# A change to a kernel

A Trainium2 kernel in raw Bass. Each change is traced through the code before it is run; then its result is given, and at the end why.

## The inputs

From the reference program:

~~~python
D_MODEL = 1024
BATCH = 1
SEQ = 256
DEPTH = 2
EPS = 1e-5
HEAD_DIM = 64
SSD_HEADS = 8
SSD_WIDTH = SSD_HEADS * HEAD_DIM
SSD_GROUPS = 2
SSD_STATE = 128
SSD_CHUNK = 128
CONV_K = 4
XBC_WIDTH = SSD_WIDTH + 2 * SSD_GROUPS * SSD_STATE
MOBA_HEADS = 4
MOBA_WIDTH = MOBA_HEADS * HEAD_DIM
MOBA_BLOCK = 256
MOBA_TOPK = 3
MOBA_QBLOCK = 64
SWA_HEADS = 4
SWA_KV_HEADS = 2
SWA_WIDTH = SWA_HEADS * HEAD_DIM
SWA_KV_WIDTH = SWA_KV_HEADS * HEAD_DIM
SWA_WINDOW = 128
SWA_BLOCK = 128
MIX_WIDTH = SSD_WIDTH + MOBA_WIDTH + SWA_WIDTH
N_IN = SSD_WIDTH + XBC_WIDTH + SSD_HEADS + 3 * MOBA_WIDTH + SWA_WIDTH + 2 * SWA_KV_WIDTH
PEER_HEADS = 8
PEER_TOPK = 16
PEER_NKEYS = 128
PEER_EXPERTS = PEER_NKEYS * PEER_NKEYS
PEER_DKEY = 256
PEER_HALF = PEER_DKEY // 2
PEER_CHUNK = 128
NSA_HEADS = 8
NSA_HEAD_DIM = 64
NSA_KV_HEADS = 2
NSA_GROUP = NSA_HEADS // NSA_KV_HEADS
NSA_WIDTH = NSA_HEADS * NSA_HEAD_DIM
KV_WIDTH = NSA_KV_HEADS * NSA_HEAD_DIM
CMP_LEN = 32
CMP_STRIDE = 16
def setup_inputs(seed=0):
    out = dict(first_inputs(seed))
    for name, value in second_inputs(seed + 1).items():
        if name != "x":
            out[name + "_2"] = value
    return out
def setup_inputs(seed=0):
    import zlib
    import numpy as np
    out = dict(_drawn_inputs(seed))
    spreads = {}
    factors = {'norm2_g': 2.884,
     'conv_b': 4.935,
     'ssd_norm_g': 3.953,
     'moba_norm_g': 4.514,
     'swa_sinks': 3.444,
     'swa_norm_g': 4.372,
     'ffn1_pre_g_2': 2.911,
     'ffn1_post_g_2': 3.714,
     'nsa_out_g_2': 3.427,
     'ret_gn_g_2': 6.096,
     'mix_post_g_2': 3.098,
     'xa_pre_g_2': 3.483,
     'xa_post_g_2': 3.343,
     'ffn2_pre_g_2': 5.3,
     'ffn2_post_g_2': 7.359}
    for name, (base, spread) in spreads.items():
        noise = np.random.default_rng([zlib.crc32(name.encode()), seed]).standard_normal(out[name].shape)
        drawn = base * np.exp(spread * noise) if base else spread * noise
        out[name] = __import__('jax').numpy.asarray(drawn.astype(out[name].dtype))
    for name, factor in factors.items():
        out[name] = (out[name] * factor).astype(out[name].dtype)
    return out
~~~

## The kernel

This version passes the check below. Parts that the changes do not touch are left out, as marked.

~~~python
from contextlib import ExitStack
import concourse.bass as bass
import numpy as np
from concourse import mybir
F32 = mybir.dt.float32
F32R = mybir.dt.float32r
BF16 = mybir.dt.bfloat16
U32 = mybir.dt.uint32
ALU = mybir.AluOpType
ACT = mybir.ActivationFunctionType
AX = mybir.AxisListType
P = 128
DEPTH = 2
D = 1024
T = 256
TT = T // P
KC = D // P
# ... lines 18 to 24 stand in the diff
HD = 64
SSD_H = 8
# ... lines 27 to 34 left out
LEAD = 2 * CHOOSE
POOLED = 11
# ... lines 37 to 47 stand in the diff
FC = D_FF // P
NSA_H, NSA_G = 8, 2
# ... lines 50 to 54 left out
C_ID, C_STRICT, C_KEEP, C_CAUS, C_BAND, C_IOTA, C_END = np.cumsum([0, 128, 128, 384, 256, 384, 128]).tolist()
R1 = dict(zip(["n1", "n2", "ssd", "moba", "swa", "dtb", "alog", "dsk", "sink", "end"],
# ... lines 57 to 74 left out
    def fill(self, name, n, bank=None, times=1, parts=0, of=None, last=None, start=0):
# ... lines 76 to 93 left out
def plan_first(before=None):
# ... lines 95 to 98 left out
        p.tile("ada", len(ADA_FRONT))
# ... lines 100 to 108 left out
    def late(*tiles):
        for j in tiles if not before else ():
            p.fill("late", 1, start=j)
# ... lines 112 to 131 left out
    p.fill("sPT", ATT_H)
    p.fill("sO", 1)
# ... lines 134 to 144 stand in the diff
    p.fill("U", 1, bank=0, times=TURNS, parts=1)
    p.fill("U", 1, bank=1, times=TURNS, parts=1, start=1)
    if before:
        p.fill("Ux0", 1, bank=1, times=TURNS - AHEAD, parts=1)
    for n, (layer, t, u) in enumerate(expert_order()):
# ... lines 150 to 224 left out
        self.plan, self.l, self.part = plan, l, part
        self.bf, self.be, self.tl, self.tu = banks_filled, banks_emptied, tiles_landed, tiles_used
        self.ps, self.ring = ps, ring
    def bank(self, name, i=0):
        return self.ps[:, self.plan.fills[name, i][0], :]
# ... lines 230 to 235 left out
    def filled(self, name, i=0, it=0):
        if (name, i) in self.plan.last_part:
            return self.part(self.plan, self.l, *self.plan.last_part[name, i]).done()
        b, _, n = self.plan.fills[name, i]
        return self.bf[b], self.l * self.plan.fill_count[b] + it + (self.plan.fill_base[b] + n + 1)
    def emptied(self, name, i=0, it=0):
        b, n = self._use(name, i, it)
        return self.be[b], n + 2
    def fill_sem(self, name, i=0):
        return self.bf[self.plan.fills[name, i][0]]
    def empty_sem(self, name, i=0):
        return self.be[self.plan.fills[name, i][0]]
# ... lines 248 to 252 left out
    def landed(self, name, i):
        s, n = self._tile(name, i)
        return self.tl[s], 16 * n + 16
# ... lines 256 to 262 left out
    def slot_over(self, slot):
        tiles = [key for key in self.plan.tiles if self._tile(*key)[0] == slot]
        return self.tu[slot], len(tiles) + 1
# ... lines 266 to 272 left out
    def landed(self):
        return self.sems["landed"][self.r], 16 * self.turn + 16
    def raw_free(self):
        return self.sems["lower_ready"], self._count(0)
# ... lines 277 to 294 left out
def two_mixers_and_peer_then_nsa_retention_memory(nc, a, out, gates_dram, mem_dram, ada_dram):
    firsts = [plan_first()]
# ... lines 297 to 299 left out
    with ctx:
        def sb(name, n, dt=F32):
            return ctx.enter_context(nc.sbuf_tensor(name, [P, n], dt))
        def sem(name):
            return ctx.enter_context(nc.semaphore(name))
        ring_at = -(-nc.sbuf_base // 32) * 32
        ring = ctx.enter_context(nc.sbuf_tensor("weights", [P, RING, TILE], F32))
# ... lines 307 to 309 left out
        scr = sb("scr", 6144)
        mod_at = -(-nc.sbuf_base // 32) * 32
        mod = sb("mod", 6 * D)
# ... lines 313 to 315 left out
        h_all = h[:, :, :].rearrange("p a n -> p (a n)")
        hT_at = -(-nc.sbuf_base // 32) * 32
        hT = ctx.enter_context(nc.sbuf_tensor("hT", [P, KC, T], F32))
        cst = sb("cst", C_END)
        rowp = sb("rowp", R1["end"])
        colp = sb("colp", K2["end"])
        st = sb("stats", 384)
        diag = ctx.enter_context(nc.sbuf_tensor("diag", [P, TT, P], F32))
# ... lines 324 to 328 left out
        raw_landed = [sem(f"raw{r}_landed") for r in range(4)]
# ... lines 330 to 336 left out
        piece_sems = {"landed": raw_landed, "upper_ready": upper_ready, "upper_used": upper_used,
                      "lower_ready": lower_ready, "parts_done": parts_done}
        signals = {}
        def S(name):
            if name not in signals:
                signals[name] = sem(name)
            return signals[name]
        def expert_part(l, it, n):
            return Part(it + (firsts[l].turn_base + firsts[l].turns - TURNS), n, piece_sems)
        def part(plan, l, name, i, after=0):
            return Part(l * plan.turns + plan.turn_base, plan.parts[name, i] + after, piece_sems)
        def at(plan, l):
            return At(plan, l, banks_filled, banks_emptied, tiles_landed, tiles_used, ps, ring, part)
        ident = cst[:, C_ID:C_ID + P]
        strict = cst[:, C_STRICT:C_STRICT + P]
        keep = cst[:, C_KEEP:C_KEEP + 384]
        tri, tri_ones, ones = keep[:, 0:P], keep[:, 0:2 * P], keep[:, P:2 * P]
# ... lines 354 to 357 left out
        def view(buf, at_, n, pat=None, **kw):
# ... lines 359 to 372 left out
        xs = view(scr, 0, 1024, "p (a n) -> p a n", a=TT)
        xdt = view(scr, 1024, 1024, "p (a n) -> p a n", a=TT)
        Aseg = view(scr, 2048, 768, "p (b n) -> p b n", b=2)
# ... lines 376 to 385 stand in the diff
            return view(*(((scr, 3328), (scr, 3840), (scr, 4352), (scr, 4864), (scr, 5376), (work, 14888),
                           (work, 15400))[j]), NBLK)
# ... lines 388 to 417 left out
        raw = ring[:, 0:2, :].rearrange("p s (r n) -> p (s r) n", r=2)
# ... lines 419 to 422 left out
        hT_up = hT1_span[:, step:step + KC, :]
        hT1 = hT_up, hT1_span[:, 0:KC, :]
# ... lines 425 to 474 left out
        SS, RR, RS = st[:, 0:8], st[:, 8:16], st[:, 16:24]
        EPS1_COL, EPS2_COL = st[:, 320:321], st[:, 321:322]
        unscaled_eps = st[:, 324:326]
        def stat(i, n):
# ... lines 479 to 486 stand in the diff
            def load(k, name, i, src):
                sp.wait_ge(*k.slot_free(name, i))
                sp.dma_start(k.tile(name, i), src).then_inc(k.land_sem(name, i), 16)
            def load_raw(plan, l, src):
                for (name, i), n in plan.parts.items():
                    e = part(plan, l, name, i)
                    sp.wait_ge(*e.raw_free())
                    sp.dma_start(raw[:, e.r, :], src[bass.ds(l, 1), n].rearrange("o p n -> p (o n)"))\
                        .then_inc(raw_landed[e.r], 16)
# ... lines 496 to 504 stand in the diff
            def load_late(s):
                if s >= LATE_BUFS:
                    sp.wait_ge(S("late_used"), s - LATE_BUFS + 1)
                sp.dma_start(late_sub(s), a["ada_l"][s]).then_inc(late_landed[s % LATE_BUFS], 16)
# ... lines 509 to 520 stand in the diff
                    for s in range(*(late_loads[n] if l == 0 and n in late_loads else (0, 0))):
                        load_late(s)
                def spill(n):
                    for j in range(2):
                        sp.wait_ge(*k.emptied("G", j, 2 * n + 1))
                    sp.dma_start(gates_dram[n], gates_out[n % 2]).then_inc(gates_spilled[n % 2], 16)
# ... lines 527 to 535 left out
                def load_ada(s):
# ... lines 537 to 542 left out
                        sp.dma_start(ada_bias_row[0:1, :], a["ada_b"][1:2, tile * NBLK:(tile + 1) * NBLK])\
                            .then_inc(S("ada_bias_in"), 16)
                    if s >= 4:
                        sp.wait_ge(S("ada_used"), s - 3)
                    sp.dma_start(ada_sub(s), a["ada_s"][s]).then_inc(ada_landed[s % 4], 16)
                def keep_row(tile):
                    sp.wait_ge(*k.emptied("row", tile))
                    for b in range(2):
                        c = tile * NBLK + b * (NBLK // 2)
                        sp.dma_start(ada_dram[0:1, c:c + NBLK // 2], ada_row[b]).then_inc(ada_kept[b], 16)
                for n, (layer, t, u) in enumerate(expert_order()):
# ... lines 554 to 562 stand in the diff
                                load_ada(s)
# ... lines 564 to 606 left out
        def _(pe):
# ... lines 608 to 612 left out
            def transposes(k, name, src, signal, value, busy=0, banks=range(4)):
                if busy:
                    keep_busy(k, name, busy)
                for t in range(TT):
                    pe.wait_ge(S(signal), value + (t + 1))
                    pe.sem_inc(S("held"), 1)
                    for i in banks:
                        if t == 0:
                            pe.wait_ge(*k.free(name, i))
                        for e in range(2):
                            c = 2 * i + e
                            m = nc.tensor.transpose(k.bank(name, i)[:, (2 * e + t) * P:(2 * e + t + 1) * P],
                                                    src[:, t, c * P:(c + 1) * P], ident)
                        if t == TT - 1:
                            m.then_inc(k.fill_sem(name, i), 1)
            def scaled_transposes(k, name, value, busy=0, src=x, signal="diag"):
                if busy:
                    keep_busy(k, name, busy)
                for t in range(TT):
                    pe.wait_ge(S(signal), value + (t + 1))
                    pe.sem_inc(S("held"), 1)
                    for i in range(4):
                        if t == 0:
                            pe.wait_ge(*k.free(name, i))
                        for e in range(2):
                            c = 2 * i + e
                            m = mm(k.bank(name, i)[:, (2 * e + t) * P:(2 * e + t + 1) * P],
                                   src[:, t, c * P:(c + 1) * P], diag[:, t, :], start=True, stop=True,
                                   skip_group_check=True)
                        if t == TT - 1:
                            m.then_inc(k.fill_sem(name, i), 1)
# ... lines 644 to 721 left out
                pe.sem_inc(S("held"), 1)
# ... lines 723 to 765 left out
            def half_by_token(k, l, name, i, src=hT2, fresh=None):
# ... lines 767 to 777 left out
                for t in range(TT):
                    for n in range(2):
                        for c in range(4):
                            if fresh and nb == 0 and t == 0 and c % 2 == 0:
                                wait_for_half(fresh, n, first_c + c)
                            s_ = src[n] if fresh and nb == 0 else src[1 - n]
# ... lines 784 to 809 left out
            for l in range(DEPTH):
                k = at(firsts[l], 0)
                def late_sum(*tiles):
                    for j in tiles if l == 0 else ():
                        s = KC * j + KC
                        pe.wait_ge(S("late_used"), s)
                        pe.wait_ge(*k.free("late", j))
                        mm(k.bank("late", j), ones, late_acc[j], start=True, stop=True)\
                            .then_inc(k.fill_sem("late", j), 1)
                for i, c_ in enumerate(ADA_FRONT if l == 0 else ()):
                    pe.wait_ge(*k.landed("ada", i))
# ... lines 821 to 841 stand in the diff
                    pe.wait_ge(*k.free("seg", i))
                    b = k.bank("seg", i)
                    mm(b[:, 0:T], Aseg[:, i % 2, 0:P], tri_ones, start=True, stop=False, skip_group_check=True)
                    mm(b[:, P:T], Aseg[:, i % 2, 2 * P:3 * P], tri, start=False, stop=True, skip_group_check=True)
                    mm(b[:, T:3 * P], Aseg[:, i % 2, P:2 * P], tri, start=True, stop=True, skip_group_check=True)\
                        .then_inc(k.fill_sem("seg", i), 1)
# ... lines 848 to 920 left out
                pe.drain().then_inc(k.fill_sem("y", 0), 1)
                pe.drain().then_inc(k.fill_sem("y", 1), 1)
                for i in range(4):
                    if i % 2 == 0:
                        signal, banks = ("att_out", (2, 3)) if i == 0 else ("ssd_out", (0, 1))
                        transposes(k, "yT", h, signal, l * TT, banks=banks)
# ... lines 927 to 932 stand in the diff
                for i in range(8):
                    hp, t = i // 2, i % 2
                    for c in range(4 * hp, 4 * hp + 4 if t == 0 else 4 * hp):
                        pe.wait_ge(*k.emptied("wq", c))
                    pe.sem_inc(S("held"), 1)
                    pe.wait_ge(*k.free("s", i))
                    for j in range(4):
                        c = 4 * hp + j
                        key = colp[:, K1["k1" if j % 2 == 0 else "k2"]:][:, 0:P]
# ... lines 942 to 948 stand in the diff
                        by_feature(expert_part(l, 0, n), k.bank("U", u), hT1)
# ... lines 950 to 999 left out
                               skip_group_check=True).then_inc(k.fill_sem("acc", 2 * t_ + dh), 1)
# ... lines 1001 to 1015 left out
                        pe.sem_inc(S("held"), 1)
# ... lines 1017 to 1034 left out
                            pe.sem_inc(S("held"), 1)
# ... lines 1036 to 1114 left out
                pe.sem_inc(S("held"), 1)
# ... lines 1116 to 1177 left out
                pe.sem_inc(S("held"), 1)
                for i in range(4):
                    pe.wait_ge(*k.emptied("xv", i))
                pe.sem_inc(S("held"), 1)
# ... lines 1182 to 1184 left out
                    pe.sem_inc(S("held"), 1)
# ... lines 1186 to 1212 left out
        def _(act):
# ... lines 1214 to 1225 left out
            def take(k, name, i, dst, func=ACT.Copy, src=None, **kw):
                act.wait_ge(*k.filled(name, i))
                f(dst, k.bank(name, i) if src is None else src, func, **kw).then_inc(k.empty_sem(name, i), 1)
# ... lines 1229 to 1236 left out
            def upper_part(p_):
                act.wait_ge(*p_.landed())
                act.wait_ge(*p_.upper_free())
                act.wait_ge(*p_.upper_copied())
                f(upper[:, p_.r % SPLIT, :], raw[:, p_.r, :], ACT.Copy).then_inc(upper_ready, 1)
            def parts_ahead(plan, l, name, first_, n):
                for i in range(first_, first_ + n):
                    if plan.parts[name, i] + SPLIT < len(plan.parts):
                        upper_part(part(plan, l, name, i, after=SPLIT))
            def upper_tokens(k, name, signal, banks=range(4), to=hT_up):
                for i in banks:
                    act.wait_ge(*k.filled(name, i))
# ... lines 1249 to 1258 stand in the diff
                act.dma_start(rowp[:, c0:], a["row1"][l:l + 1, c0:].broadcast_to([P, R1["end"] - c0]))\
                    .then_inc(S("par1_in"), 16)
            def col1_in(l):
                act.dma_start(colp[:, 0:K1["end"]], a["col1"][l]).then_inc(S("col1_in"), 16)
            def mod_back(c0, c1):
                for b in range(2):
# ... lines 1265 to 1271 stand in the diff
                f(RR[:, n:n + 1], SS[:, n:n + 1], ACT.Sqrt, bias=eps).then_inc(S("front_deviation"), 1)
            act.wait_ge(S("eps_set"), 1)
            act.wait_ge(S("x_in"), 16)
            for t in range(TT):
                front_deviation(x[:, t, :], h[:, t, :], t, EPS1_COL)
            for l in range(DEPTH):
                k = at(firsts[l], 0)
# ... lines 1279 to 1307 stand in the diff
                    if i:
                        ahead("xbc", i)
                    take(k, "xbc", i, xpad[:, 2 * i:2 * i + 2, 3:259])
                    if i == 0:
                        act.wait_ge(S("col1_in"), l * 16 + 16)
                    act.drain()
                    for c in (2 * i, 2 * i + 1):
                        m = f(conv[:, c, :], xpad[:, c, 0:T], ACT.Identity, scale=colp[:, K1["cw"] + 4 * c:][:, 0:1],
                              bias=colp[:, K1["cb"] + c:][:, 0:1])
# ... lines 1317 to 1375 left out
                for i in range(8):
                    ahead("wq", i)
                    for e in range(2):
                        act.wait_ge(*k.filled("wq", 2 * i + e))
                        act.sem_inc(S("held"), 1)
                        m = f(qT[:, 2 * i + e, :], k.bank("wq", 2 * i + e)[:, 0:T], ACT.Copy)
                    m.then_inc(S("wq_first"), 1)
                for n in range(SPLIT):
                    upper_part(expert_part(l, 0, n))
# ... lines 1385 to 1391 stand in the diff
                        act.wait_ge(S("gated"), l * (2 * TURNS) + (2 * (t - AHEAD) + 2))
                    mine = gact[t % AHEAD][:, u, :, :]
                    if t < AHEAD or l == 0:
                        f(mine, k.bank("U", u), ACT.Gelu).then_inc(k.empty_sem("U", u), 1)
                        return
                    banks = k.bank("U", u), k.bank(*(("Ux1", t) if u else ("Ux0", 0)))
# ... lines 1398 to 1414 left out
                    act.sem_inc(S("held"), 1)
# ... lines 1416 to 1490 left out
            for l in range(DEPTH):
# ... lines 1492 to 1495 left out
                        act.sem_inc(S("held"), 1)
# ... lines 1497 to 1505 left out
                        act.sem_inc(S("held"), 1)
# ... lines 1507 to 1511 left out
                        act.sem_inc(S("held"), 1)
# ... lines 1513 to 1520 left out
                act.sem_inc(S("held"), 1)
# ... lines 1522 to 1540 left out
                                act.sem_inc(S("held"), 1)
# ... lines 1542 to 1549 left out
                        act.sem_inc(S("held"), 1)
# ... lines 1551 to 1580 left out
                    act.sem_inc(S("held"), 1)
# ... lines 1582 to 1632 left out
                for i in range(XH):
                    act.wait_ge(S("xmax"), l * XH + (i + 1))
                    for t in range(TT):
                        j = 2 * i + t
                        m = f(Px[:, i, t * T:(t + 1) * T], k.bank("xS", i)[:, t * T:(t + 1) * T], ACT.Exp,
                              bias=st[:, 272 + j:273 + j], accum_out=st[:, 280 + j:281 + j])
# ... lines 1639 to 1655 left out
        def _(v):
# ... lines 1657 to 1666 left out
            def take(k, name, i, dst, src=None, scale=1.0):
                v.wait_ge(*k.filled(name, i))
                v.tensor_scalar(dst, k.bank(name, i) if src is None else src, scale, None, ALU.mult)\
                    .then_inc(k.empty_sem(name, i), 1)
            def masked_max(k, name, i, bias, dst, heads, top):
                v.wait_ge(*k.filled(name, i))
                v.sem_inc(S("held"), 1)
                for t in range(TT):
                    c = slice(0, P) if t == 0 else slice(P, 3 * P)
                    j = top + t * heads + i
                    m = v.tensor_tensor_reduce(out=dst[:, c], in0=k.bank(name, i)[:, c], in1=bias[:, c],
                                               scale=1.0, scalar=LOWEST, op0=ALU.add, op1=ALU.max,
# ... lines 1679 to 1690 left out
            def lower_tokens(k, name, lower_, signal, before, banks=range(4), upper_=hT_up):
                for n, i in enumerate(banks):
                    v.wait_ge(S(signal), before + (n + 1))
                    v.tensor_tensor(lower_[:, 2 * i:2 * i + 2, :].rearrange("p c t -> p (c t)"), k.bank(name, i),
                                    upper_[:, 2 * i:2 * i + 2, :].bitcast(F32).rearrange("p c t -> p (c t)"),
                                    ALU.subtract).then_inc(k.empty_sem(name, i), 1)
# ... lines 1697 to 1702 left out
            for l in range(DEPTH):
# ... lines 1704 to 1731 stand in the diff
                    v.tensor_scalar(acc, w[:, 0, :], cT[:, 0:1], None, ALU.mult)
                    for c in range(1, ADA_DVE):
                        v.drain()
# ... lines 1735 to 1740 stand in the diff
                    for t in range(TT):
# ... lines 1742 to 1758 stand in the diff
                    parts_ahead(firsts[l], 0, name, first_, n)
                def late_pieces(first_, n):
                    for s in range(first_, first_ + n if l == 0 else first_):
                        tile, i = divmod(s, KC)
                        acc = late_acc[tile]
                        v.wait_ge(late_landed[s % LATE_BUFS], 16 * (s // LATE_BUFS) + 16)
                        v.drain()
# ... lines 1766 to 1778 stand in the diff
                    for t in range(TT):
                        v.wait_ge(S("front_deviation"), TT + (t + 1))
                        v.reciprocal(RS[:, 2 + t:3 + t], RR[:, 2 + t:3 + t])
# ... lines 1782 to 1788 left out
                    v.sem_inc(S("held"), 1)
# ... lines 1790 to 1842 left out
                def decayed(i):
                    v.wait_ge(*k.emptied("seg", i))
                    v.tensor_tensor(Ldec[:, i, :], Ldec[:, i, :], cbm[:, i // 4, :], ALU.mult).then_inc(S("m_ssd"), 1)
                seg_in(0)
                seg_in(1)
# ... lines 1848 to 1854 stand in the diff
                for i in range(ATT_H):
                    masked_max(k, "mS", i, caus, mP[:, i, :], ATT_H, 176)
                v.drain()
# ... lines 1858 to 1864 stand in the diff
                    v.tensor_tensor(xdt[:, t, :].rearrange("p (h d) -> p h d", d=HD),
                                    k.bank("xs", t).rearrange("p (h d) -> p h d", d=HD),
                                    column(stat(136 + 8 * t, 8), HD), ALU.mult)
                    v.tensor_tensor(xs[:, t, :].rearrange("p (h d) -> p h d", d=HD),
                                    k.bank("xs", t).rearrange("p (h d) -> p h d", d=HD),
                                    column(rowp[:, R1["dsk"]:R1["dsk"] + 8], HD), ALU.mult)\
                        .then_inc(k.empty_sem("xs", t), 1)
# ... lines 1872 to 1881 left out
                v.tensor_tensor(halves(224, 4), sink, halves(200, 4), ALU.subtract)
                v.tensor_scalar(stat(208, 8), stat(200, 8), -1.0, None, ALU.mult).then_inc(S("smax"), 1)
                seg_in(6)
                seg_in(7)
# ... lines 1886 to 1892 stand in the diff
                ahead("z", 1)
# ... lines 1894 to 1930 left out
                for t in range(TT):
                    v.scalar_tensor_tensor(out=h[:, t, 0:SSD_W], in0=h[:, t, 0:SSD_W], scalar=RS[:, t:t + 1],
# ... lines 1933 to 1944 stand in the diff
                for nb in range(2):
                    c = slice(nb * NBLK, (nb + 1) * NBLK)
                    for t in range(TT):
                        if nb == 1 and t == 0:
                            v.wait_ge(S("early1"), l + 1)
                        else:
                            v.wait_ge(*k.filled("wout", 2 * nb + t))
                        v.tensor_tensor(tmpA[:, t, :], k.bank("wout", 2 * nb + t), mod[:, 2 * D:3 * D][:, c], ALU.mult)\
                            .then_inc(k.empty_sem("wout", 2 * nb + t), 1)
                        v.drain()
                        m = v.tensor_tensor(x[:, t, c], x[:, t, c], tmpA[:, t, :], ALU.add)
# ... lines 1956 to 1971 stand in the diff
                        v.tensor_tensor(qT[:, 2 * i + e, :], k.bank("wq", 2 * i + e)[:, T:2 * T], qT[:, 2 * i + e, :],
                                        ALU.add).then_inc(k.empty_sem("wq", 2 * i + e), 1)
# ... lines 1974 to 1990 left out
                    v.sem_inc(S("held"), 1)
# ... lines 1992 to 1996 left out
                for a0, a1, n, at_ in ((0, PROWS, PK, 0), (PROWS, PK, 4, PROWS * PK)):
                    shape = [P, 16, a1 - a0, n]
                    v.tensor_tensor(cand[:, :, at_:at_ + (a1 - a0) * n].rearrange("p g (a b) -> p g a b", b=n),
                                    pair[:, :, 0, a0:a1].rearrange("p g (a o) -> p g a o", o=1).broadcast_to(shape),
                                    pair[:, :, 1, 0:n].rearrange("p g (o b) -> p g o b", o=1).broadcast_to(shape),
                                    ALU.add)
                v.drain()
                largest_8(range(16), cand, Vc)
# ... lines 2005 to 2011 stand in the diff
                    v.tensor_single_scalar(Cd[:, j, :], Cu.rearrange("p g k -> p (g k)"), n, op)
# ... lines 2013 to 2084 left out
                        v.sem_inc(S("held"), 1)
# ... lines 2086 to 2124 left out
                            v.sem_inc(S("held"), 1)
# ... lines 2126 to 2137 left out
                        v.tensor_tensor(tmpX[:, t, nb * NBLK:(nb + 1) * NBLK], k.bank("acc", i),
                                        mod[:, 5 * D + nb * NBLK:5 * D + (nb + 1) * NBLK], ALU.mult)\
                            .then_inc(k.empty_sem("acc", i), 1)
# ... lines 2141 to 2162 left out
                    v.tensor_scalar(diag[:, t, :], ident, RS[:, 2 + t:3 + t], None, ALU.mult).then_inc(S("diag"), 1)
# ... lines 2164 to 2167 left out
                        v.sem_inc(S("held"), 1)
# ... lines 2169 to 2201 left out
                    v.sem_inc(S("held"), 1)
# ... lines 2203 to 2209 left out
                        v.sem_inc(S("held"), 1)
# ... lines 2211 to 2235 left out
                                v.sem_inc(S("held"), 1)
# ... lines 2237 to 2254 left out
                        v.sem_inc(S("held"), 1)
# ... lines 2256 to 2266 left out
                        v.sem_inc(S("held"), 1)
# ... lines 2268 to 2532 left out
def kernel(**inputs):
# ... lines 2534 to 2536 left out
    cat = np.concatenate
    experts, parts1, parts2, row1, col1, row2, col2 = [], [], [], [], [], [], []
    for l in range(DEPTH):
        w = p["w_in"][l]
        z, xbc, dt, mq, mk, mv, sq, sk, sv = np.split(w, np.cumsum([512, 1024, 8, 256, 256, 256, 256, 128]), 1)
# ... lines 2542 to 2546 left out
        row1.append(cat([p[n][l] for n in ("norm1_g", "norm2_g", "ssd_norm_g", "moba_norm_g", "swa_norm_g",
                                           "dt_bias", "a_log", "d_skip", "swa_sinks")]))
# ... lines 2549 to 2566 left out
        pe = p["cmp_pe_2"][l].reshape(2, JP, P).transpose(2, 0, 1).reshape(P, 32)
        w2 = p["cmp_w2_2"][l].reshape(2, 2, P, HD).transpose(2, 0, 1, 3).reshape(P, 256)
        col2.append(cat(cols + [pe, w2], 1))
    ada_l, ada_s = (w.reshape(KC, P, ADA_TILES, NBLK).transpose(2, 0, 1, 3).reshape(ADA_SUBS, P, NBLK)
# ... lines 2571 to 2576 stand in the diff
        "row2": np.stack(row2 + row2[:1]), "col2": np.stack(col2 + col2[:1]), "const1": constants_first(), "const2": constants_second(),
# ... lines 2578 to 2588 left out
~~~

## The check

Each version is built for the chip and then run in the instruction-level simulator with its race detector on. The run must end, and the outputs must be finite and agree with the reference within bounds. A version can fail by a data race, a semaphore race, a deadlock, NaN or inf, wrong values, a read of memory that it has not written, or a refusal by the build. The simulator fills memory that was never written with NaN and refuses most reads of bytes that still belong to an earlier tile.

## Change 1, to the kernel above

~~~diff
--- before.py
+++ after.py
@@ -18,7 +18,7 @@
 NBLK = 512
 TILE = KC * NBLK
 RING = 4
-ADA_DVE = 6
+ADA_DVE = 5
 PART = TILE // 2
 NEG = -1e30
 LOWEST = -3.0e38
@@ -37,11 +37,11 @@
 AHEAD = CHOOSE + GROUPS // 4 + 2
 ADA_TILES = 6 * D // NBLK
 ADA_SUBS = KC * ADA_TILES
-ADA_FRONT = (8, 9, 2, 0, 3, 1)
-ADA_BACK = (4, 5, 6, 7, 10, 11)
+ADA_FRONT = (2, 0, 3, 1)
+ADA_BACK = (4, 5, 8, 9, 6, 7, 10, 11)
 ADA_LATE = KC * len(ADA_BACK)
 LATE_BUFS = 7
-FIRST_SLOT = 2
+FIRST_SLOT = 0
 EXPERTS = 4 * TURNS
 EPS1, EPS2 = 1e-5, 1e-6
 D_FF = 2816
@@ -134,11 +134,11 @@
     p.fill("y", 2)
     p.fill("yT", 4)
     p.fill("wout", 4, last=(2, 2, 3, 3))
-    late(2, 3)
+    late(2, 3, 4, 5)
     p.fill("h2T", 4)
     p.fill("wq", 16, last=[i // 2 for i in range(16)])
     p.fill("s", 8)
-    late(4, 5)
+    late(6, 7)
     p.fill("eT", 2, bank=4)
     p.fill("G", 2, bank=6, times=GROUPS)
     p.fill("acc", 4, bank=4)
@@ -376,10 +376,6 @@
         tmpA = view(work, 0, 1024, "p (b n) -> p b n", b=2)
         tmpX = view(scr, 2048, 2048, "p (a n) -> p a n", a=TT)
         final_g = view(scr, 4864, D)
-        hT_all = hT[:, :, :].rearrange("p c t -> p (c t)")
-        def ada_bias(c):
-            b, at_ = (scr, 0) if c < 4 else (hT_all, 8)
-            return b[0:1, (c - at_) * NBLK:(c - at_ + 1) * NBLK]
         late_acc = [view(mod, NBLK * c, NBLK) for c in ADA_BACK]
         def late_sub(s):
             j = s % LATE_BUFS
@@ -479,8 +475,10 @@
             return st[:, i:i + n]
         def halves(i, n):
             return st[:, i:i + TT * n].rearrange("p (a n) -> p a n", a=TT)
-        cT = stat(300, 8)
+        cT, cT_next = stat(300, 8), stat(300, 9)
         craw = stat(308, 8)
+        shift_bias, scale_bias, gain_1 = (stat(328 + 8 * j, 8) for j in range(3))
+        gain_col, shift_col = stat(352, 8), stat(360, 8)
         block = ctx.enter_context(nc.Block())
         @block.sync
         def _(sp):
@@ -496,9 +494,18 @@
             k = at(firsts[0], 0)
             for (name, i), n in firsts[0].tiles.items():
                 sp.sem_inc(S("held"), 1)
+                if n >= 2:
+                    sp.wait_ge(*k.landed("ada", n - 2))
+                    sp.sem_inc(S("held"), 1)
+                if n == len(ADA_FRONT) - 1:
+                    sp.wait_ge(*k.slot_over(0))
+                    e = part(firsts[0], 0, "xbc", 0)
+                    sp.wait_ge(*e.raw_free())
+                    sp.dma_start(raw[:, e.r, :], a["parts1"][0, 0]).then_inc(raw_landed[e.r], 16)
                 load(k, name, i, a["ada_w"][n])
-            late_loads = {2: (0, 4), 3: (4, 7), 5: (7, 11), 6: (11, 15), 7: (15, 19), 8: (19, 23), 13: (23, 26),
-                          14: (26, 29), 15: (29, 32), 18: (32, 37), 19: (37, 39), 21: (39, 43), 23: (43, 47)}
+            late_loads = {2: (0, 4), 3: (4, 7), 5: (7, 12), 6: (12, 17), 7: (17, 22), 8: (22, 27), 13: (27, 32),
+                          14: (32, 37), 15: (37, 42), 18: (42, 48), 19: (48, 55), 21: (55, 59), 22: (59, 61),
+                          23: (61, 63)}
             def late_bias_in(tile):
                 c = ADA_BACK[tile] * NBLK
                 sp.dma_start(late_acc[tile][0:1, :], a["ada_b"][0:1, c:c + NBLK]).then_inc(S("late_bias_in"), 16)
@@ -509,12 +516,13 @@
             sp.wait_ge(S("late_zero"), 1)
             for tile in range(len(ADA_BACK)):
                 late_bias_in(tile)
-            sp.wait_ge(*k.slot_over(0))
             sp.wait_ge(*k.slot_over(1))
             sp.sem_inc(S("held"), 1)
             for l in range(DEPTH):
                 k = at(firsts[l], 0)
                 for (name, i), n in firsts[l].parts.items():
+                    if l == 0 and n == 0:
+                        continue
                     e = part(firsts[l], 0, name, i)
                     sp.wait_ge(*e.raw_free())
                     sp.dma_start(raw[:, e.r, :], a["parts1"][l, n]).then_inc(raw_landed[e.r], 16)
@@ -554,9 +562,8 @@
                     e = expert_part(l, 0, n)
                     sp.wait_ge(*e.raw_free())
                     sp.dma_start(raw[:, e.r, :], a["experts"][l, n]).then_inc(raw_landed[e.r], 16)
-                    if l == 0 and n == 1:
-                        for s in range(47, ADA_LATE):
-                            load_late(s)
+                    if l == 0 and n == 0:
+                        load_late(ADA_LATE - 1)
                     if l + 1 < DEPTH:
                         for s in range(ADA_SUBS):
                             if ada_sub_step(s) + 4 == n:
@@ -821,21 +828,18 @@
                     pe.wait_ge(*k.free("ada", i))
                     w = k.tile("ada", i).rearrange("p (c n) -> p c n", c=KC)
                     for c in range(ADA_DVE, KC):
-                        mm(k.bank("ada", i), cT[:, c:c + 1].broadcast_to([P, P]), w[:, c, :], start=(c == ADA_DVE),
-                           stop=False)
-                    if i == 0:
-                        pe.wait_ge(S("mod_bias"), 32)
-                        pe.sem_inc(S("held"), 1)
-                    mm(k.bank("ada", i), ones[0:1, :], ada_bias(c_), start=False, stop=False)
-                    if i == len(ADA_FRONT) - 1:
-                        transposes(k, "hT", h, "h1_half", 0, banks=(0, 1))
+                        for b_ in range(4):
+                            mm(k.bank("ada", i)[:, 2 * b_:2 * b_ + 2], w[:, c, b_ * P:(b_ + 1) * P], cT_next[:, c:c + 2],
+                               start=(c == ADA_DVE and b_ == 0), stop=False, skip_group_check=True)
                     pe.wait_ge(S("ada_acc"), i + 1)
-                    mm(k.bank("ada", i), ones, mod[:, c_ * NBLK:(c_ + 1) * NBLK], start=False, stop=True)\
-                        .then_inc(k.fill_sem("ada", i), 1)
+                    for b_ in range(4):
+                        m = mm(k.bank("ada", i)[:, 2 * b_:2 * b_ + 2], mod[:, c_ * NBLK + b_ * P:][:, 0:P], ones[:, 0:2],
+                               start=False, stop=True, skip_group_check=True)
+                    m.then_inc(k.fill_sem("ada", i), 1)
                     pe.drain().then_inc(k.used_sem("ada", i), 1)
-                if l == 0:
-                    transposes(k, "hT", h, "h1", 0, banks=(2, 3))
-                else:
+                    if i == 1:
+                        scaled_transposes(k, "hT", 0, signal="x_diag")
+                if l:
                     transposes(k, "hT", h, "h1", l * TT, busy=5)
                 def seg(i):
                     pe.wait_ge(S("seg_in"), l * SSD_H + (i + 1))
@@ -927,6 +931,7 @@
                     if i == 3:
                         late_sum(2, 3)
                     half_by_token(k, 0, "wout", i, src=hT1, fresh=(k, "yT", "upper1", l * 12 + 4, True))
+                late_sum(4, 5)
                 transposes(k, "h2T", h, "h2", l * TT, busy=2)
                 for i in range(8):
                     doubled_by_feature(k, 0, "wq", i, (k, "h2T", "upper1", l * 12 + 8), src=hT1, both=hT1_both)
@@ -942,7 +947,7 @@
                         m = mm(k.bank("s", i)[:, j * P:(j + 1) * P], qT[:, c, t * P:(t + 1) * P], key,
                                start=True, stop=True, skip_group_check=True)
                     m.then_inc(k.fill_sem("s", i), 1)
-                late_sum(4, 5)
+                late_sum(6, 7)
                 def first_layer(n, t, u):
                     pe.wait_ge(*k.free("U", u, t))
                     if t < AHEAD or l == 0:
@@ -1249,10 +1254,9 @@
                     f(to[:, 2 * i:2 * i + 2, :].rearrange("p c t -> p (c t)"), k.bank(name, i), ACT.Copy)\
                         .then_inc(S(signal), 1)
             act.dma_start(craw, a["c"]).then_inc(S("c_in"), 16)
-            act.dma_start(scr[0:1, 0:4 * NBLK], a["ada_b"][0:1, 0:4 * NBLK]).then_inc(S("mod_bias"), 16)
-            act.dma_start(hT_all[0:1, 0:2 * NBLK], a["ada_b"][0:1, 8 * NBLK:10 * NBLK]).then_inc(S("mod_bias"), 16)
             act.dma_start(cst[:, :], a["const1"]).then_inc(S("const_in"), 16)
             act.dma_start(x[:, :, :], a["x"][0].rearrange("(a p) n -> p a n", a=TT)).then_inc(S("x_in"), 16)
+            act.dma_start(stat(328, 24), a["front_col"]).then_inc(S("front_col_in"), 16)
             act.wait_ge(S("c_in"), 16)
             f(cT, craw, ACT.Silu).then_inc(S("cond"), 1)
             def row1_in(l, c0=0):
@@ -1265,7 +1269,6 @@
                     act.wait_ge(ada_kept[b], 16 * (c1 * D // NBLK))
                 act.dma_start(mod[:, c0 * D:c1 * D], ada_dram[0:1, c0 * D:c1 * D].broadcast_to([P, (c1 - c0) * D]))\
                     .then_inc(S("mod_in"), 16)
-            act.dma_start(rowp[:, 0:D], a["row1"][0:1, 0:D].broadcast_to([P, D])).then_inc(S("n1_in"), 16)
             def front_deviation(src, junk, n, eps):
                 f(junk, src, ACT.Square, scale=float(D) ** -0.5, accum_out=SS[:, n:n + 1])
                 act.drain()
@@ -1279,29 +1282,38 @@
                 def exp_a():
                     act.wait_ge(S("par1_in"), l * 16 + 16)
                     f(stat(168, 8), rowp[:, R1["alog"]:R1["alog"] + 8], ACT.Exp).then_inc(S("exp_a"), 1)
-                for i, c_ in enumerate(ADA_FRONT if l == 0 else ()):
-                    if i == len(ADA_FRONT) - 1:
-                        upper_tokens(k, "hT", "upper1", (0, 1))
-                    take(k, "ada", i, mod[:, c_ * NBLK:(c_ + 1) * NBLK])
-                    if i == len(ADA_FRONT) - 2:
-                        act.wait_ge(*k.slot_over(2))
-                        upper_part(part(firsts[0], 0, "xbc", 0))
+                def modulated(half):
+                    act.wait_ge(S("front_cols"), half + 1)
+                    for i in (2 * half, 2 * half + 1):
+                        act.wait_ge(*k.filled("hT", i))
+                        act.sem_inc(S("held"), 1)
+                        for whole in range(2):
+                            for c in (2 * i, 2 * i + 1):
+                                m = f(h_all[:, c * T:(c + 1) * T] if whole else hT_up[:, c, :],
+                                      k.bank("hT", i)[:, (c % 2) * T:(c % 2 + 1) * T], ACT.Identity,
+                                      scale=gain_col[:, c:c + 1], bias=shift_col[:, c:c + 1])
+                            m.then_inc(S("whole1" if whole else "upper1"), 1)
                 def late_take(*tiles):
                     for j in tiles if l == 0 else ():
                         c = ADA_BACK[j]
                         take(k, "late", j, mod[:, c * NBLK:(c + 1) * NBLK])
                 if l == 0:
+                    modulated(0)
+                    act.wait_ge(*k.slot_over(2))
+                    upper_part(part(firsts[0], 0, "xbc", 0))
+                    modulated(1)
                     upper_part(part(firsts[0], 0, "xbc", 1))
                 else:
                     exp_a()
                 def ahead(name, first_, n=1):
                     parts_ahead(firsts[l], 0, name, first_, n)
-                upper_tokens(k, "hT", "upper1", (2, 3) if l == 0 else range(4))
                 if l == 0:
+                    col1_in(0)
                     act.dma_start(mem[:, :, :], a["mem"][0].rearrange("(a p) n -> p a n", a=TT))\
                         .then_inc(S("mem_in"), 16)
-                    col1_in(0)
                     row1_in(0, D)
+                else:
+                    upper_tokens(k, "hT", "upper1")
                 ahead("xbc", 0)
                 act.wait_ge(S("xpad0"), l + 1)
                 for i in range(4):
@@ -1385,7 +1397,7 @@
                 for i in range(8):
                     g_ = 16 * (i % 2) + 4 * (i // 2)
                     take(k, "s", i, sc[:, g_:g_ + 4, :])
-                late_take(4, 5)
+                late_take(6, 7)
                 def gelu(n, t, u):
                     act.wait_ge(*expert_part(l, 0, n).done())
                     if t >= AHEAD:
@@ -1704,28 +1716,30 @@
                 k = at(firsts[l], 0)
                 if l == 0:
                     v.memset(xpad[:, :, 0:3], 0.0).then_inc(S("xpad0"), 1)
-                def modulated(half):
-                    c = slice(half * NBLK, (half + 1) * NBLK)
-                    gain = mod[:, D:2 * D][:, c]
-                    if half == 0:
-                        v.wait_ge(S("n1_in"), 16)
-                        v.wait_ge(S("front_deviation"), TT)
-                        v.reciprocal(RS[:, 0:TT], RR[:, 0:TT])
-                    for i in range(2 * half + 2, 2 * half + 4):
-                        v.wait_ge(*k.emptied("ada", i))
-                    v.sem_inc(S("held"), 1)
-                    v.scalar_tensor_tensor(out=gain, in0=gain, scalar=1.0, in1=rowp[:, R1["n1"]:R1["n1"] + D][:, c],
-                                           op0=ALU.add, op1=ALU.mult)
+                def front_columns(half):
+                    c = slice(4 * half, 4 * half + 4)
+                    scale, shift = (k.bank("ada", 2 * half + j)[:, 0:8].rearrange("p (b e) -> p b e", e=2)[:, :, 0]
+                                    for j in range(2))
+                    v.wait_ge(*k.filled("ada", 2 * half))
+                    v.tensor_tensor(gain_col[:, c], scale, scale_bias[:, c], ALU.add)\
+                        .then_inc(k.empty_sem("ada", 2 * half), 1)
                     v.drain()
-                    for t in range(TT):
-                        v.scalar_tensor_tensor(out=h[:, t, c], in0=x[:, t, c], scalar=RS[:, t:t + 1], in1=gain,
-                                               op0=ALU.mult, op1=ALU.mult)
-                        v.drain()
-                        m = v.tensor_tensor(h[:, t, c], h[:, t, c], mod[:, 0:D][:, c], ALU.add)
-                        m.then_inc(S("h1" if half else "h1_half"), 1)
+                    v.tensor_tensor(gain_col[:, c], gain_col[:, c], gain_1[:, c], ALU.mult)
+                    v.wait_ge(*k.filled("ada", 2 * half + 1))
+                    v.tensor_tensor(shift_col[:, c], shift, shift_bias[:, c], ALU.add)\
+                        .then_inc(k.empty_sem("ada", 2 * half + 1), 1)
+                    v.drain().then_inc(S("front_cols"), 1)
+                def lower_halves(half):
+                    for i in (2 * half, 2 * half + 1):
+                        v.wait_ge(S("whole1"), i + 1)
+                        v.tensor_tensor(hT1[1][:, 2 * i:2 * i + 2, :].rearrange("p c t -> p (c t)"),
+                                        h_all[:, i * NBLK:(i + 1) * NBLK],
+                                        hT_up[:, 2 * i:2 * i + 2, :].bitcast(F32).rearrange("p c t -> p (c t)"),
+                                        ALU.subtract).then_inc(k.empty_sem("hT", i), 1)
                 for i, c_ in enumerate(ADA_FRONT if l == 0 else ()):
-                    if i == len(ADA_FRONT) - 1:
-                        modulated(0)
+                    if i == 0:
+                        v.wait_ge(S("front_col_in"), 16)
+                        v.tensor_scalar(scale_bias, scale_bias, 1.0, None, ALU.add)
                     v.wait_ge(*k.landed("ada", i))
                     w = k.tile("ada", i).rearrange("p (c n) -> p c n", c=KC)
                     acc = mod[:, c_ * NBLK:(c_ + 1) * NBLK]
@@ -1735,6 +1749,17 @@
                         m = v.scalar_tensor_tensor(out=acc, in0=w[:, c, :], scalar=cT[:, c:c + 1], in1=acc,
                                                    op0=ALU.mult, op1=ALU.add)
                     m.then_inc(S("ada_acc"), 1)
+                    if i == 1:
+                        v.wait_ge(S("const_in"), 16)
+                        v.wait_ge(S("front_deviation"), TT)
+                        v.reciprocal(RS[:, 0:TT], RR[:, 0:TT])
+                        v.drain()
+                        for t in range(TT):
+                            v.tensor_scalar(diag[:, t, :], ident, RS[:, t:t + 1], None, ALU.mult)\
+                                .then_inc(S("x_diag"), 1)
+                    elif i == 2:
+                        front_columns(0)
+                        lower_halves(0)
                 def scaled_and_shifted(gain, shift, value, signal):
                     for t in range(TT):
                         v.tensor_tensor(h[:, t, :], x[:, t, :], gain, ALU.mult)
@@ -1742,17 +1767,19 @@
                         v.wait_ge(S("deviation"), value + (t + 1))
                         v.reciprocal(RS[:, t:t + 1], RR[:, t:t + 1])
                         v.drain()
-                        v.scalar_tensor_tensor(out=h[:, t, :], in0=h[:, t, :], scalar=RS[:, t:t + 1], in1=shift,
-                                               op0=ALU.mult, op1=ALU.add).then_inc(S(signal), 1)
+                        n = D // len(shift)
+                        for j, s_ in enumerate(shift):
+                            c = slice(j * n, (j + 1) * n)
+                            m = v.scalar_tensor_tensor(out=h[:, t, c], in0=h[:, t, c], scalar=RS[:, t:t + 1], in1=s_,
+                                                       op0=ALU.mult, op1=ALU.add)
+                        m.then_inc(S(signal), 1)
                 if l == 0:
-                    lower_tokens(k, "hT", hT1[1], "upper1", 0, (0,))
-                    modulated(1)
-                    v.drain()
-                    lower_tokens(k, "hT", hT1[1], "upper1", 1, (1,))
+                    front_columns(1)
                     v.wait_ge(*k.slot_over(3))
                     lower_part(part(firsts[0], 0, "xbc", 0))
+                    lower_halves(1)
                 else:
-                    scaled_and_shifted(mod[:, D:2 * D], mod[:, 0:D], TT, "h1")
+                    scaled_and_shifted(mod[:, D:2 * D], [mod[:, 0:D]], TT, "h1")
                     lower_part(part(firsts[l], 0, "xbc", 1))
                     v.memset(xpad[:, :, 0:3], 0.0).then_inc(S("xpad0"), 1)
                 def ahead(name, first_, n=1):
@@ -1766,13 +1793,12 @@
                         v.scalar_tensor_tensor(out=acc, in0=late_sub(s), scalar=cT[:, i:i + 1], in1=acc,
                                                op0=ALU.mult, op1=ALU.add).then_inc(S("late_used"), 1)
                 if l == 0:
-                    lower_tokens(k, "hT", hT1[1], "upper1", 2, (2, 3))
                     lower_part(part(firsts[0], 0, "xbc", 1))
                     v.wait_ge(S("late_bias_in"), 16 * len(ADA_BACK))
                 else:
                     lower_tokens(k, "hT", hT1[1], "upper1", l * 12)
                 for i in range(4):
-                    late_pieces(4 * i, 4)
+                    late_pieces(5 * i, 5)
                     ahead("xbc", i)
                 if l == 0:
                     v.wait_ge(S("const_in"), 16)
@@ -1848,7 +1874,7 @@
                 ahead("mq", 0, 2)
                 seg_in(2)
                 seg_in(3)
-                late_pieces(16, 3)
+                late_pieces(20, 5)
                 ahead("sq", 0)
                 if l == 0:
                     v.wait_ge(S("mem_kept"), 16)
@@ -1858,7 +1884,7 @@
                 v.tensor_scalar(stat(184, 8), stat(176, 8), -1.0, None, ALU.mult).then_inc(S("mmax"), 1)
                 seg_in(4)
                 seg_in(5)
-                late_pieces(19, 3)
+                late_pieces(25, 5)
                 ahead("sq", 1)
                 for t in range(TT):
                     v.wait_ge(*k.filled("xs", t))
@@ -1886,7 +1912,7 @@
                 v.drain()
                 for i in range(4):
                     decayed(i)
-                late_pieces(22, 3)
+                late_pieces(30, 5)
                 ahead("z", 0)
                 for i in (4, 5):
                     decayed(i)
@@ -1933,12 +1959,13 @@
                                            in1=rowp[:, R1["ssd"]:R1["ssd"] + SSD_W], op0=ALU.mult, op1=ALU.mult)\
                         .then_inc(S("ssd_out"), 1)
                 ahead("wout", 0)
-                late_pieces(25, 5)
+                late_pieces(35, 6)
                 lower_tokens(k, "yT", hT1[1], "upper1", l * 12 + 6, (0, 1))
                 ahead("wout", 1)
-                late_pieces(30, 2)
-                for j in range(2 if l == 0 else 0):
+                late_pieces(41, 7)
+                for j in range(4 if l == 0 else 0):
                     v.wait_ge(*k.emptied("late", j))
+                v.sem_inc(S("held"), 1)
                 gain2 = mod[:, 4 * D:5 * D]
                 v.scalar_tensor_tensor(out=gain2, in0=gain2, scalar=1.0, in1=rowp[:, R1["n2"]:R1["n2"] + D],
                                        op0=ALU.add, op1=ALU.mult)
@@ -1956,16 +1983,22 @@
                         if nb == 1:
                             m.then_inc(S("x_mixed"), 1)
                     v.drain()
-                for j in range(2, 4 if l == 0 else 2):
-                    v.wait_ge(*k.emptied("late", j))
-                scaled_and_shifted(gain2, mod[:, 3 * D:4 * D], 2 * l * TT, "h2")
+                if l == 0:
+                    for j in (4, 5):
+                        v.wait_ge(*k.filled("late", j))
+                    v.sem_inc(S("held"), 1)
+                    scaled_and_shifted(gain2, [k.bank("late", j) for j in (4, 5)], 0, "h2")
+                    for j in (4, 5):
+                        v.drain().then_inc(k.empty_sem("late", j), 1)
+                else:
+                    scaled_and_shifted(gain2, [mod[:, 3 * D:4 * D]], 2 * l * TT, "h2")
                 ahead("wout", 2)
                 lower_tokens(k, "h2T", hT1[1], "upper1", l * 12 + 8)
                 ahead("wout", 3)
-                late_pieces(32, 4)
+                late_pieces(48, 4)
                 for i in range(8):
                     ahead("wq", i)
-                    late_pieces(36 + 2 * i, 2 if i < 6 else 0)
+                    late_pieces(52 + 2 * i, 2 if i < 6 else 0)
                     v.wait_ge(S("wq_first"), l * 8 + (i + 1))
                     v.sem_inc(S("held"), 1)
                     for e in range(2):
@@ -2005,7 +2038,7 @@
                 best_16(16, cand, sc_c, Vc, Cu)
                 v.tensor_tensor(gate, Vc[:, :, :], Vc[:, :, 0:1].broadcast_to([P, 16, PK]), ALU.subtract)\
                     .then_inc(S("gmax"), 1)
-                for j in range(4, 6 if l == 0 else 4):
+                for j in range(6, 8 if l == 0 else 6):
                     v.wait_ge(*k.emptied("late", j))
                 for j, (op, n) in enumerate(((ALU.logical_shift_right, 4), (ALU.bitwise_and, 15),
                                              (ALU.logical_shift_right, 2), (ALU.bitwise_and, 3))):
@@ -2571,6 +2604,7 @@
                     for w in p["ada_w"])
     arrays = {
         "x": p["x"], "c": p["c"].reshape(KC, P).T, "mem": p["mem_2"], "final_g": p["final_g"], "ada_b": p["ada_b"],
+        "front_col": cat([w.reshape(-1, P).T for w in (p["ada_b"][0][0:2 * D], p["norm1_g"][0])], 1),
         "experts": np.stack(experts), "ada_w": weight_tiles(p["ada_w"][0])[list(ADA_FRONT)],
         "ada_l": cat([ada_l[KC * c:KC * c + KC] for c in ADA_BACK]), "ada_s": ada_s,
         "parts1": np.stack(parts1), "parts2": np.stack(parts2), "row1": np.stack(row1), "col1": np.stack(col1),
~~~

### Trace

**Step 1. Hunks in order.**
- Constants: `ADA_DVE` 6→5, four front tiles (2,0,3,1), eight back tiles, `FIRST_SLOT` 0.
- Plan: `late(2, 3, 4, 5)` after `wout`, `late(6, 7)` after `s`.
- `ada_bias` and its bytes in scr and hT are gone.
- - Stats: `cT_next` 300–308, `front_col` columns 328–351, `gain_col` 352–359, `shift_col` 360–367.
- SP: waits between tile loads, part 0 loaded early, a new `late_loads`, and piece 63 at expert 0.
- PE: ada products in column form into 8 PSUM columns; `scaled_transposes` fills hT; `late_sum(4,5)` and `late_sum(6,7)`.
- ACT: bias and n1 DMAs dropped, `front_col` DMA added, `modulated` writes hT_up and h_all.
- DVE: `front_columns`, `lower_halves`, x_diag, a new piece schedule, and late 4,5 read from PSUM.
- Host: `front_col`.

**Step 2. Column products.** `mm(bank[:, 2b:2b+2], w[:, c, b*P:...], cT_next[:, c:c+2], start=(c == ADA_DVE and b_ == 0))`. The output is w.T @ cT, so feature p of chunk b lands at partition p, column 2b. One start at c=5, b=0 clears the bank's bits on all four quadrants. For b=1..3 the first write finds clear bits and overwrites, as the Trainium skill's PSUM page states for groups on disjoint columns. c=6 and c=7 then add, and the `mod` block against `ones[:, 0:2]` sums the DVE share c=0..4 over partitions. Do the odd columns matter? At c=7 the operand reads stats column 308, which is craw[0]: written by the c DMA before Silu, hence finite. `[:, :, 0]` keeps the even columns only. DVE covers 0..4 and PE 5..7, so none is missing.

**Step 3. Bias and gain.** The host puts ada_b[0:2048] as 16 columns, shift in 328–335 and scale in 336–343, then norm1_g in 344–351. Those match `shift_bias, scale_bias, gain_1`. Tiles 2,0 are scale and shift for features 0–511; 3,1 for the rest. `front_columns(half)` takes `ada 2*half` as scale and the next as shift. Gain is (scale + bias + 1)·g, because `scale_bias` gets 1.0 once at i==0 after `front_col_in`. DVE drains lie between that write and its read. Each tensor_tensor has at most one PSUM input. `v.drain().then_inc(S("front_cols"), 1)` orders the ACT reads. The column map agrees with the row form.

**Step 4. hT.** x chunk.T @ diag gives x·RS with features on partitions. `x_diag` follows `front_deviation`, which follows `x_in`, so x and diag exist. ACT applies `Identity(scale·in + bias)` with per-partition gain and shift, which is the right form here. upper1 rises once per bank, four in all, so later offsets +4 and +8 and 12 per layer hold. `lower_halves` waits whole1 i+1; ScalarE is strict FIFO and the hT_up writes come before the h_all writes, so both are present. h_all held only Square's junk, written by the same engine and drained before Sqrt. The hT empty increment now follows ACT's last bank read through whole1. Ordered.

**Step 5. Start-up cycle?** Tiles 0..3 take slots 0..3. SP holds tile 3 for `slot_over(0)`, which needs PE's ada 0, which needs tile 0 and `ada_acc` 1; neither needs tile 3. PE does ada 0, ada 1, then waits x_diag, which DVE gives after i==1. DVE at i==2 increments `ada_acc` 3 before `front_columns(0)` and needs only ada 0,1. `lower_halves(0)` needs ACT `modulated(0)`, which needs hT 0,1 and front_cols 1. ACT then waits `slot_over(2)`, which is PE's ada 2. DVE's i==3 and front_cols 2 need tile 3. `lower_part` of part 0 follows ACT's upper of part 0, placed before `modulated(1)`. Raw part 0 is in slot 0 after its release; part 1 and later come after `slot_over(1)`. No cycle appears.

**Step 6. Piece totals.** DVE: 5·4=20, 25, 30, 35, 41, 48, 52, then 6·2=64. Loads: 0–62 contiguous, then 63. `late_sum(4,5)` needs 48, reached before gain2; `late_sum(6,7)` needs 64, reached in the wq loop.

**Step 7. SP against DVE.** Load s waits for s−6 uses, and part n waits for lower n−4. Part 5 loads 7..11 (max wait 5), given by the first five pieces, which parts 2 and 3 loaded. Part 6 loads to 16 (wait 10), part 7 to 21 (15), part 8 to 26 (20); each wait is met by pieces already landed. Does `late_pieces(25, 5)` hang? It needs 27–29 from part 13, hence lower 9. The part order is left out. Key 23 in the passing table implies 24 parts, and seg, which needs dt, precedes `ahead("mq", 0, 2)`; a two-part group before mq fits, giving mq 6,7. Then `ahead("mq", 0, 2)` lowers 8,9 and `sq` 0 lowers 10, so part 13 is released. Part 14 (32–36, wait 30) and part 15 (37–41, wait 35) follow likewise. Part 18 needs lower 14 from `ahead("wout", 0)`; its loads 42–47 wait at most 41, reached by `late_pieces(35, 6)`. So 41–47 land. Part 19 to 54 waits 48; 21 to 58 waits 52; 22 to 60 waits 54; 23 to 62 waits 56; piece 63 waits 57, reached at wq i=2, and is used at i=5. With another order part 13 might hang, but the printed lines favour this one.

**Step 8. Late 0–3 before gain2.** DVE now waits for `emptied("late", 2/3)` before it handles wout. PE issues `late_sum(2, 3)` before wout part 3, after late_used 32, and parts 14 and 15 are lowered by then. PE needs no wout bank emptied for that. ACT's `late_take(2, 3)` is in left-out lines. It would hang only if placed after the wait for x_mixed, and that cannot be checked.

**Step 9. Late 4,5 from PSUM.** `scalar_tensor_tensor` takes h from SBUF and the shift from one 512-column bank; D//2 = 512. One PSUM tensor input is legal. Both banks are released by drains after both t, once each, and ACT no longer takes them. h2 precedes the h2T transposes, and late_sum(4,5) precedes them on PE. `gain2` is tiles 8,9 = late 2,3, and `ADA_BACK` puts shift tiles 6,7 at late 4,5 and gate tiles 10,11 at late 6,7. Final waits cover 6,7. Indices agree.

**Step 10. Removed waits.** `mod_bias` and `n1_in` go with their reads; in layer 1 `row1_in` has default c0=0. `ones` was used on PE before without a printed `const_in` wait near it, so that wait lies in unseen lines. Zeroing of `late_acc`, now with tiles 8,9, is also unseen; DVE waits for all eight bias rows. Other uses of stats columns above 328 are not printed.

**Step 11. Weighing.** Every printed count, bank and index agrees. The riskiest new access is the PSUM read of late 4,5, closed by `v.wait_ge(*k.filled("late", j))` and the drains that release it. What remains is hang risk from ACT's unseen `late_take(2, 3)` and the part order, and a read of memory that was never written if the unseen zeroing names fixed columns. The forecast is a pass.

Verdict before the run: it passes the check (chance of passing: 77 in 100).

### Result

The version failed with a data race.

~~~text
RaceCondition: Single-core race (core 0)
WRITE(mod) without proper synchronization with prior op WRITE(hT1_span_53) which is DVE instruction #29, but this WRITE is only synchronized with DVE instructions through #27.
Prior Instruction I-28170 : DVE TensorTensor wait:S[whole1]>=2 out=[dt.float32r@hT1_span_53_set+512:[[12288, 128], [1, 512]]] in=[dt.float32@h_set+512:[[2048, 128], [1, 512]], dt.float32@hT1_span_53_set+10752:[[12288, 128], [1, 512]]] op=AluOpType.subtract  update:S[bank5_emptied]++1
Current Instruction I-28172 : DVE TensorScalarPtr wait:S[slot3_landed]>=16 out=[dt.float32@mod_set+512:[[6144, 128], [1, 512]]] in=[dt.float32@weights_set+12288:[[16384, 128], [1, 512]], dt.float32@stats_set+300:[[384, 128], [1, 1]]] op0=AluOpType.mult reverse0=False op1=AluOpType.bypass reverse1=False apply_transpose=False is_tensor_scalar_addr=False is_scalar_tensor_tensor=False is_tensor_tensor_scan=False negate_second_output=False 
~~~

## Trying a fix

The current line is the first product of `i == 3`: `c_` is 1, so `acc` is `mod[:, 512:1024]`, fed from weights slot 3. The prior line is the subtract of `lower_halves(0)` for bank 1, which writes `hT1_span` at 512. The two ranges share bytes: the span has 12288 columns and its upper half starts at 10240, so likely it begins at `mod`, and `hT1[1]` lies on `mod[:, 0:2048]`. No drain separates the writes, and a drain alone would still let the product destroy the lower halves of chunks 2 and 3. The change set this off by calling `lower_halves(0)` after `i == 2`. The lower halves must follow the last front product and PE's read of it. `front_columns(1)` supplies both: it waits for both ada fills and ends in a drain. Banks 2 and 3 already come after it.

~~~diff
--- before.py
+++ after.py
@@ -1760,5 +1760,4 @@
                     elif i == 2:
                         front_columns(0)
-                        lower_halves(0)
                 def scaled_and_shifted(gain, shift, value, signal):
                     for t in range(TT):
@@ -1776,4 +1775,5 @@
                 if l == 0:
                     front_columns(1)
+                    lower_halves(0)
                     v.wait_ge(*k.slot_over(3))
                     lower_part(part(firsts[0], 0, "xbc", 0))
~~~

All four products and PE's reads of them now precede every write of `hT1[1]`, with a drain between, so neither order nor data is lost. `front_columns(1)` needs only ada 2 and 3, and `modulated(1)` only `front_cols` 2 and hT banks 2 and 3, so the delayed releases close no cycle. No count changes. Risk remains in what the early stop hid: the late piece schedule, the place of `late_take(2, 3)`, and the PSUM read of late 4 and 5. Chance of passing: 73 in 100.

The patched version deadlocked.

~~~text
DeadlockException: Deadlock detected!
simulate(): machine quiescent with 13 timeline(s) still parked — deadlock:
  Core 0: PE is stuck at I-8629 (EventSemaphore, just before kernel.py:631): h1 (Sem179) is 2 and must be >= 3. Everything found on this core that adds to it has run; DVE I-30713 (TensorScalarPtr, kernel.py:1772) is the last in program order.
  Core 0: DVE is stuck at I-30719 (TensorTensor, kernel.py:1706): upper1 (Sem166) is 12 and must be >= 13. ACT I-24633 (Activation, kernel.py:1254) would add 1, but ACT is stuck at it; 11 more instructions would add to it.
  Core 0: SP is stuck at I-861 (DMACopy, kernel.py:528): lower_ready (Sem130) is 158 and must be >= 159. PL I-1738 (Tens
~~~

### A second try, on top of the first

The run shows that the first cause was right and its patch held: the race is gone, layer 0's front completes, and a fault it hid shows in layer 1. PE stands with `h1` at 2 and wants 3: `transposes(k, "hT", h, "h1", l * TT, busy=5)` waits for `l * TT + 1`. The old `modulated(1)` raised `h1` twice in layer 0; the change deleted it, so only layer 1's `scaled_and_shifted` adds, twice. No increment is left. DVE at `upper1` 12, wanting 13, waits for ACT's `upper_tokens`, which needs that hT; SP's line, at `lower_ready` 158 and wanting 159, is cut, but likely follows. The base must count the layers that raise `h1`, `l - 1` of them before this one. `upper1` keeps four per site, so 12 per layer, and `h2` keeps two.

~~~diff
--- before.py
+++ after.py
@@ -841,5 +841,5 @@
                         scaled_transposes(k, "hT", 0, signal="x_diag")
                 if l:
-                    transposes(k, "hT", h, "h1", l * TT, busy=5)
+                    transposes(k, "hT", h, "h1", (l - 1) * TT, busy=5)
                 def seg(i):
                     pe.wait_ge(S("seg_in"), l * SSD_H + (i + 1))
~~~

In layer 1 PE now waits for `h1` 1 and 2, each raised after the matching half of `h` is written, so both order and progress hold, and the ACT and DVE waits clear behind it. Layer 0 ran through, with its piece schedule and late sums. What remains is another user of `h1` in left-out lines, or a second count in layer 1 or a wrong value that the deadlock hid. Chance of passing: 88 in 100.

The patched version passed the check.

The pass bears out both patches together: the race and the layer 1 hang are gone, though the patched version was not run on a chip. Each patch cures one fault, the first the race and the second the hang. The first gives up doing `lower_halves(0)` before the last front tile, which bank 0 did not need: only bank 1 collides, so deferring that bank alone would do. That `hT1_span` begins at `mod` rests on left-out lines, as "likely" says.

## Why change 1 failed

The rule comes from the message: a write must be ordered after an earlier write to the same bytes, and issue order on DVE does not count as that order. Before the change, `modulated(1)` and its `v.drain()` stood between the last front sum and the lowering of bank 1.

A chip would compute wrong values even with perfect ordering, since tile 1's sums would replace lower halves that PE had yet to use (from the code; not run).

The second rule: a count waited for must be one that the increments left in the code can reach, so a wait whose base counts earlier layers hangs once one of them stops raising the semaphore.

The trace in hindsight. Step 4 went wrong. It closed with "Ordered" after checking who produces the operands of `lower_halves`, but never asked what else occupies its destination `hT1[1]`. Its bytes were assumed private.

The printed code hinted at sharing: `mod_at` is recorded just before `mod`, `hT_at` just before `hT`, and `hT_up` and the lower half are two slices of one `hT1_span`, `step` apart. The old code also lowered bank 1 only after `modulated(1)`, which read `mod[:, 0:D][:, c]`, and a `v.drain()`. An order that a change removes deserves the question of what it protected.

Step 10 went through removed waits but not removed increments. The deleted `m.then_inc(S("h1" if half else "h1_half"), 1)` fed layer 1's wait, so "Every printed count, bank and index agrees" in step 11 is also false. The first patched version then hung on that count. The piece schedule and the PSUM read of late 4 and 5, which steps 7 and 9 accepted, passed in the patched version.

To carry over. When a change moves a write earlier, find every buffer that shares its bytes and check both the order and which value survives. When it deletes a block, recount every remaining wait on the semaphores that block incremented.
